# Re-timing of the side work (LRU, retention, memory norm, cross-attention) against the weight stream, and the entry to the K projection

A Trainium2 kernel in raw Bass, reviewed for correctness before it was run.

## The reference

~~~python
import jax, jax.numpy as jnp
from jax import lax
import numpy as np
D_MODEL = 2048
BATCH = 1
SEQ = 256
DEPTH = 1
MEM_LEN = 256
NORM_EPS = 1e-6
SWA_Q_HEADS = 16
SWA_KV_HEADS = 4
SWA_HEAD_DIM = 64
SWA_WINDOW = 128
SWA_BLOCK = 128
SWA_Q_W = SWA_Q_HEADS * SWA_HEAD_DIM
SWA_KV_W = SWA_KV_HEADS * SWA_HEAD_DIM
RET_HEADS = 8
RET_HEAD_DIM = 128
RET_CHUNK = 128
RET_W = RET_HEADS * RET_HEAD_DIM
RET_ROPE_BASE = 10000.0
LRU_WIDTH = 1024
LRU_BLOCKS = 8
LRU_BLOCK_DIM = LRU_WIDTH // LRU_BLOCKS
LRU_CONV = 4
LRU_C = 8.0
N_BRANCH = 3
BRANCH_W = 1024
IN_SPLIT_SIZES = (SWA_Q_W, SWA_KV_W, SWA_KV_W,
                  RET_W, RET_W, RET_W, RET_W,
                  LRU_WIDTH, LRU_WIDTH,
                  D_MODEL, D_MODEL, D_MODEL)
IN_W = sum(IN_SPLIT_SIZES)
XATTN_HEADS = 4
XATTN_HEAD_DIM = D_MODEL // XATTN_HEADS
FFN_DIM = 5504
FFN_CONV = 3
kernel_name = "hybrid_swa_retention_rglru_convffn_trunk"
def rms_norm(x, g):
    x32 = x.astype(jnp.float32)
    y = x32 * lax.rsqrt(jnp.mean(x32 * x32, axis=-1, keepdims=True) + NORM_EPS)
    return (y * g.astype(jnp.float32)).astype(x.dtype)
def causal_dwconv(x, w, b):
    width = w.shape[0]
    y = lax.conv_general_dilated(
        x, w[:, None, :].astype(x.dtype), window_strides=(1,), padding=[(width - 1, 0)],
        dimension_numbers=("NWC", "WIO", "NWC"), feature_group_count=x.shape[-1])
    return y + b.astype(x.dtype)
def sliding_window_attention(q, k, v, sinks):
    b, s, hq, dh = q.shape
    hkv = k.shape[2]
    g = hq // hkv
    nb = s // SWA_BLOCK
    qb = q.reshape(b, nb, SWA_BLOCK, hkv, g, dh)
    kb = k.reshape(b, nb, SWA_BLOCK, hkv, dh)
    vb = v.reshape(b, nb, SWA_BLOCK, hkv, dh)
    def with_prev(t):
        prev = jnp.pad(t, ((0, 0), (1, 0), (0, 0), (0, 0), (0, 0)))[:, :-1]
        return jnp.concatenate([prev, t], axis=2)
    kw = with_prev(kb)
    vw = with_prev(vb)
    scores = jnp.einsum("bnqhgd,bnkhd->bnhgqk", qb, kw).astype(jnp.float32) * (dh ** -0.5)
    blk = jnp.arange(nb)[:, None] * SWA_BLOCK
    q_pos = blk + jnp.arange(SWA_BLOCK)[None, :]
    k_pos = blk - SWA_BLOCK + jnp.arange(2 * SWA_BLOCK)[None, :]
    rel = q_pos[:, :, None] - k_pos[:, None, :]
    allowed = (rel >= 0) & (rel < SWA_WINDOW) & (k_pos[:, None, :] >= 0)
    scores = jnp.where(allowed[None, :, None, None], scores, -jnp.inf)
    sink = sinks.astype(jnp.float32).reshape(hkv, g)[None, None, :, :, None, None]
    m = jnp.maximum(jnp.max(scores, axis=-1, keepdims=True), sink)
    p = jnp.exp(scores - m)
    probs = p / (jnp.sum(p, axis=-1, keepdims=True) + jnp.exp(sink - m))
    out = jnp.einsum("bnhgqk,bnkhd->bnqhgd", probs.astype(v.dtype), vw)
    return out.reshape(b, s, hq * dh)
def rotate(t, cos, sin):
    t1, t2 = jnp.split(t, 2, axis=-1)
    return jnp.concatenate([t1 * cos - t2 * sin, t1 * sin + t2 * cos], axis=-1)
def retention(q, k, v):
    b, s, h, d = q.shape
    nc = s // RET_CHUNK
    log_gamma = jnp.log1p(-jnp.exp2(-5.0 - jnp.arange(h, dtype=jnp.float32)))
    qc = q.reshape(b, nc, RET_CHUNK, h, d)
    kc = k.reshape(b, nc, RET_CHUNK, h, d)
    vc = v.reshape(b, nc, RET_CHUNK, h, d)
    idx = jnp.arange(RET_CHUNK, dtype=jnp.float32)
    diff = idx[:, None] - idx[None, :]
    intra_decay = jnp.where(diff[None] >= 0,
                            jnp.exp(jnp.maximum(diff, 0.0)[None] * log_gamma[:, None, None]), 0.0)
    scores = jnp.einsum("bnqhd,bnkhd->bnhqk", qc, kc) * intra_decay[None, None]
    intra = jnp.einsum("bnhqk,bnkhd->bnqhd", scores, vc)
    k_decay = jnp.exp((RET_CHUNK - 1.0 - idx)[:, None] * log_gamma[None, :])
    q_decay = jnp.exp((idx + 1.0)[:, None] * log_gamma[None, :])
    chunk_kv = jnp.einsum("bnkhd,bnkhe->nbhde", kc * k_decay[:, :, None], vc)
    chunk_decay = jnp.exp(RET_CHUNK * log_gamma)[None, :, None, None]
    def step(state, kv):
        return state * chunk_decay + kv, state
    _, prev_states = lax.scan(step, jnp.zeros((b, h, d, d), jnp.float32), chunk_kv)
    inter = jnp.einsum("bnqhd,nbhde->bnqhe", qc * q_decay[:, :, None], prev_states)
    return (intra + inter).reshape(b, s, h, d)
def head_group_norm(y):
    mu = jnp.mean(y, axis=-1, keepdims=True)
    yc = y - mu
    return yc * lax.rsqrt(jnp.mean(yc * yc, axis=-1, keepdims=True) + NORM_EPS)
def rg_lru(x, w_a, b_a, w_x, b_x, lam):
    b, s, w = x.shape
    xb = x.reshape(b, s, LRU_BLOCKS, LRU_BLOCK_DIM)
    gate_r = jax.nn.sigmoid(jnp.einsum("bsnd,nde->bsne", xb, w_a).reshape(b, s, w) + b_a)
    gate_i = jax.nn.sigmoid(jnp.einsum("bsnd,nde->bsne", xb, w_x).reshape(b, s, w) + b_x)
    log_a = -LRU_C * gate_r.astype(jnp.float32) * jax.nn.softplus(-lam.astype(jnp.float32))
    a = jnp.exp(log_a)
    u = jnp.sqrt(-jnp.expm1(2.0 * log_a)) * (gate_i * x).astype(jnp.float32)
    def combine(left, right):
        a_l, b_l = left
        a_r, b_r = right
        return a_l * a_r, a_r * b_l + b_r
    _, hs = lax.associative_scan(combine, (a, u), axis=1)
    return hs.astype(x.dtype)
def hybrid_mixer(h, w_in, attn_sinks, lru_conv_w, lru_conv_b, lru_wa, lru_ba, lru_wx, lru_bx,
                 lru_lambda, w_branch, w_out):
    b, s, _ = h.shape
    proj = h @ w_in
    parts = []
    off = 0
    for size in IN_SPLIT_SIZES:
        parts.append(proj[..., off:off + size])
        off += size
    q_a, k_a, v_a, q_r, k_r, v_r, g_r, x_c, y_c, gate_a, gate_b, gate_c = parts
    o_a = sliding_window_attention(q_a.reshape(b, s, SWA_Q_HEADS, SWA_HEAD_DIM),
                                   k_a.reshape(b, s, SWA_KV_HEADS, SWA_HEAD_DIM),
                                   v_a.reshape(b, s, SWA_KV_HEADS, SWA_HEAD_DIM), attn_sinks)
    theta = RET_ROPE_BASE ** (-jnp.linspace(0.0, 1.0, RET_HEAD_DIM // 2, dtype=jnp.float32))
    ang = jnp.arange(s, dtype=jnp.float32)[:, None] * theta[None, :]
    cos = jnp.cos(ang)[:, None, :]
    sin = jnp.sin(ang)[:, None, :]
    qr = rotate(q_r.astype(jnp.float32).reshape(b, s, RET_HEADS, RET_HEAD_DIM), cos, sin)
    kr = rotate(k_r.astype(jnp.float32).reshape(b, s, RET_HEADS, RET_HEAD_DIM), cos, sin) * (RET_HEAD_DIM ** -0.5)
    vr = v_r.astype(jnp.float32).reshape(b, s, RET_HEADS, RET_HEAD_DIM)
    y_ret = head_group_norm(retention(qr, kr, vr)).reshape(b, s, RET_W).astype(h.dtype)
    o_b = jax.nn.silu(g_r) * y_ret
    xc = causal_dwconv(x_c, lru_conv_w, lru_conv_b)
    o_c = rg_lru(xc, lru_wa, lru_ba, lru_wx, lru_bx, lru_lambda) * jax.nn.gelu(y_c)
    merged = (jax.nn.sigmoid(gate_a) * (o_a @ w_branch[0])
              + jax.nn.sigmoid(gate_b) * (o_b @ w_branch[1])
              + jax.nn.sigmoid(gate_c) * (o_c @ w_branch[2]))
    return merged @ w_out
def memory_cross_attention(h, mem_n, wq, wkv, wo):
    b, s, _ = h.shape
    m = mem_n.shape[1]
    q = (h @ wq).reshape(b, s, XATTN_HEADS, XATTN_HEAD_DIM)
    kv = mem_n @ wkv
    k = kv[..., :D_MODEL].reshape(b, m, XATTN_HEADS, XATTN_HEAD_DIM)
    v = kv[..., D_MODEL:].reshape(b, m, XATTN_HEADS, XATTN_HEAD_DIM)
    scores = jnp.einsum("bshd,bmhd->bhsm", q, k).astype(jnp.float32) * (XATTN_HEAD_DIM ** -0.5)
    p = jax.nn.softmax(scores, axis=-1).astype(v.dtype)
    o = jnp.einsum("bhsm,bmhd->bshd", p, v).reshape(b, s, D_MODEL)
    return o @ wo
def conv_ffn(h, w_up, conv_w, conv_b, w_down):
    gate = causal_dwconv(h @ w_up[:, :FFN_DIM], conv_w, conv_b)
    val = h @ w_up[:, FFN_DIM:]
    return (jax.nn.silu(gate) * val) @ w_down
def setup_inputs(seed: int = 0) -> dict:
    key = jax.random.key(seed)
    ks = jax.random.split(key, 28)
    f32 = jnp.float32
    L = DEPTH
    def dense(k, shape, fan_in):
        return jax.random.normal(k, shape, f32) * (fan_in ** -0.5)
    def gain(k, shape):
        return 1.0 + 0.02 * jax.random.normal(k, shape, f32)
    def small(k, shape, scale=0.02):
        return scale * jax.random.normal(k, shape, f32)
    a_pow = jax.random.uniform(ks[10], (L, LRU_WIDTH), f32, 0.9, 0.999)
    a_base = a_pow ** (1.0 / LRU_C)
    lru_lambda = jnp.log(a_base) - jnp.log1p(-a_base)
    return {
        "x": jax.random.normal(ks[0], (BATCH, SEQ, D_MODEL), f32),
        "mem": jax.random.normal(ks[1], (BATCH, MEM_LEN, D_MODEL), f32),
        "mem_norm_g": gain(ks[2], (D_MODEL,)),
        "norm_mix_g": gain(ks[3], (L, D_MODEL)),
        "w_in": dense(ks[4], (L, D_MODEL, IN_W), D_MODEL),
        "attn_sinks": small(ks[5], (L, SWA_Q_HEADS), 0.5),
        "lru_conv_w": dense(ks[6], (L, LRU_CONV, LRU_WIDTH), LRU_CONV),
        "lru_conv_b": small(ks[7], (L, LRU_WIDTH)),
        "lru_wa": dense(ks[8], (L, LRU_BLOCKS, LRU_BLOCK_DIM, LRU_BLOCK_DIM), LRU_BLOCK_DIM),
        "lru_ba": small(ks[9], (L, LRU_WIDTH), 0.1),
        "lru_wx": dense(ks[11], (L, LRU_BLOCKS, LRU_BLOCK_DIM, LRU_BLOCK_DIM), LRU_BLOCK_DIM),
        "lru_bx": small(ks[12], (L, LRU_WIDTH), 0.1),
        "lru_lambda": lru_lambda,
        "w_branch": dense(ks[13], (L, N_BRANCH, BRANCH_W, D_MODEL), BRANCH_W),
        "w_out": dense(ks[14], (L, D_MODEL, D_MODEL), D_MODEL),
        "norm_xattn_g": gain(ks[15], (L, D_MODEL)),
        "xattn_wq": dense(ks[16], (L, D_MODEL, D_MODEL), D_MODEL),
        "xattn_wkv": dense(ks[17], (L, D_MODEL, 2 * D_MODEL), D_MODEL),
        "xattn_wo": dense(ks[18], (L, D_MODEL, D_MODEL), D_MODEL),
        "norm_ffn_g": gain(ks[19], (L, D_MODEL)),
        "ffn_w_up": dense(ks[20], (L, D_MODEL, 2 * FFN_DIM), D_MODEL),
        "ffn_conv_w": dense(ks[21], (L, FFN_CONV, FFN_DIM), FFN_CONV),
        "ffn_conv_b": small(ks[22], (L, FFN_DIM)),
        "ffn_w_down": dense(ks[23], (L, FFN_DIM, D_MODEL), FFN_DIM),
        "final_norm_g": gain(ks[24], (D_MODEL,)),
    }
def reference(x, mem, mem_norm_g, norm_mix_g, w_in, attn_sinks, lru_conv_w, lru_conv_b, lru_wa,
              lru_ba, lru_wx, lru_bx, lru_lambda, w_branch, w_out, norm_xattn_g, xattn_wq,
              xattn_wkv, xattn_wo, norm_ffn_g, ffn_w_up, ffn_conv_w, ffn_conv_b, ffn_w_down,
              final_norm_g):
    mem_n = rms_norm(mem, mem_norm_g)
    for l in range(DEPTH):
        x = x + hybrid_mixer(rms_norm(x, norm_mix_g[l]), w_in[l], attn_sinks[l], lru_conv_w[l],
                             lru_conv_b[l], lru_wa[l], lru_ba[l], lru_wx[l], lru_bx[l],
                             lru_lambda[l], w_branch[l], w_out[l])
        x = x + memory_cross_attention(rms_norm(x, norm_xattn_g[l]), mem_n, xattn_wq[l],
                                       xattn_wkv[l], xattn_wo[l])
        x = x + conv_ffn(rms_norm(x, norm_ffn_g[l]), ffn_w_up[l], ffn_conv_w[l], ffn_conv_b[l],
                         ffn_w_down[l])
    return rms_norm(x, final_norm_g)
_drawn_inputs = setup_inputs
def setup_inputs(seed=0):
    import zlib
    import numpy as np
    out = dict(_drawn_inputs(seed))
    spreads = {}
    factors = {'mem_norm_g': 8.0,
     'norm_mix_g': 3.755,
     'attn_sinks': 8.0,
     'lru_ba': 8.0,
     'lru_bx': 8.0,
     'norm_xattn_g': 8.0,
     'norm_ffn_g': 4.096,
     'ffn_conv_b': 5.89,
     'final_norm_g': 2.839}
    for name, (base, spread) in spreads.items():
        noise = np.random.default_rng([zlib.crc32(name.encode()), seed]).standard_normal(out[name].shape)
        drawn = base * np.exp(spread * noise) if base else spread * noise
        out[name] = __import__('jax').numpy.asarray(drawn.astype(out[name].dtype))
    for name, factor in factors.items():
        out[name] = (out[name] * factor).astype(out[name].dtype)
    return out
~~~

## The kernel before

This version passed the check below.

Parts that the change does not touch are left out, as marked.

~~~python
from contextlib import ExitStack
import numpy as np
import concourse.bass as bass
from concourse import mybir
P = 128
D = 2048
T = 256
KT = D // P
MEM = 256
EPS = 1e-6
BW = 1024
BT = BW // P
SWA_HEADS, SWA_KV, SWA_D = 16, 4, 64
RET_HEADS, RET_D = 8, 128
X_HEADS, X_D = 4, 512
F = 5504
FT = F // P
RING = 4
UT = 8
UW = UT * P
DOWN_K = [2] * 8 + [1] * 5 + [2] * 11
assert sum(DOWN_K) == FT and len(DOWN_K) % RING == 0
DOWN_BLOCKS = D // 512
G_CH = 26 * 2 // RING
G_VA = 1
G_RET = 8 * 8 // RING
G_BR = KT * 3 // RING
G_SQ = 4 * 8 // RING
G_UP = FT * 4 // RING
# ... lines 30 to 39 left out
G_DOWN = len(DOWN_K) // RING
FULL_ROWS = G0_DOWN * RING * P
DOWN_ROWS = FT * P
V_MEM, V_MIX, V_X, V_FFN = 0, 16, 32, 48
V_CW, V_CB, V_BA, V_BX, V_LAM = 64, 96, 104, 112, 120
V_FW, V_FB = 128, 128 + 3 * FT
NV = V_FB + FT
C_ID, C_COS, C_SIN, C_PREV, C_DIAG = 0, 128, 256, 384, 512
NC_ = 640
NDEC = 3 * P
GELU_1 = 2.0 * 0.7978845608028654
GELU_3 = GELU_1 * 0.044715
RSQRT_SEED = 0x5F3759DF
# ... lines 53 to 68 left out
def trunk_kernel(nc, x_d, mem_d, stream_d, down_d, vecs_d, sinks_d, lru_w_d, final_g_d, consts_d, decay_d, out_d):
    f32, f32r, i32 = mybir.dt.float32, mybir.dt.float32r, mybir.dt.int32
    ALU, ACT, AX = mybir.AluOpType, mybir.ActivationFunctionType, mybir.AxisListType
    KB = 256
    ctx = ExitStack()
    with ctx:
        def sb(name, shape, dt=f32):
            return ctx.enter_context(nc.sbuf_tensor(name, shape, dt))
        def sem(name):
            return ctx.enter_context(nc.semaphore(name))
# ... lines 79 to 93 left out
        def at(kib, name, shape, dt=f32):
            with ExitStack() as tmp:
                if kib:
                    tmp.enter_context(nc.sbuf_tensor(name + "_below", [P, int(kib * KB)], f32))
                return tmp.enter_context(nc.sbuf_tensor(name, shape, dt))
# ... lines 99 to 135 left out
        bank = [ctx.enter_context(nc.psum_tensor(f"bank{b}", [P, 512], f32)) for b in range(8)]
# ... lines 137 to 161 left out
        NORM = [(xr, xn, xT, V_MIX), (memr, memr, memT, V_MEM), (x1, x1n, xT, V_X), (x1, x2n, xT, V_FFN),
                (x1, None, None, None)]
        NB = KT // 2
        ALONE = (0, 3)
        XN_DVE, XN_ACT = (0, 2, 6, 10), (0, None, None, 2)
        def norm_bank(which, b):
            return bank[2 + b % 6] if which in ALONE else bank[4 + b % 4]
        P_CH = 0
        P_VA = 26
        P_RET = P_VA + 2
        P_BR = P_RET + 16
        P_OUT = P_BR + 3 * 2 * KT
        P_K = P_OUT + 8
        P_Q = P_K + KT
        P_V = P_Q + KT
        P_O = P_V + 8
        P_UP = P_O + 8
        P_DOWN = P_UP + 2 * FT
        B_VA, B_RET, B_OUT, B_V, B_O, B_DOWN = 0, 1, 9, 13, 17, 21
        def swa_groups():
            for big in range(2):
                for half in range(2):
                    yield big, half, 0, 4 * big, 4
                    yield big, half, 1, 4 * big, 2
                    yield big, half, 1, 4 * big + 2, 2
        SWA = list(swa_groups())
        LRU_PERIOD = 7
        RET_PERIOD = 5
        RET_FROM = 4
        SWA_FROM = 60
        def down_width(s):
            return DOWN_K[s] * 512
        @block.sync
        def _(sp_eng):
            def load(g, s):
                sp_eng.dma_start(raw[:, s, :], stream_d[bass.ds((g * RING + s) * P, P), :]).then_inc(raw_loaded[s], 16)
            for b in range(4):
                sp_eng.dma_start(xr[:, :, b * 512:(b + 1) * 512],
# ... lines 200 to 222 left out
        def _(pool):
# ... lines 224 to 227 left out
            pool.dma_start(decay[:, :, :], decay_d).then_inc(dec_loaded, 16)
            for h in range(RET_HEADS):
                c = h * P
                lo_half = ret[:, :, 0:2, c:c + 64].rearrange("p t k c -> p k t c")
# ... lines 232 to 234 left out
                if h == 0:
                    pool.wait_ge(prod_free, P_BR)
                if h >= 1:
                    pool.wait_ge(r_rot, 2 * h)
# ... lines 239 to 249 left out
                pool.tensor_tensor(ret_y[:, h % 2, 1, :, :], ret_y[:, h % 2, 1, :, :], gate, ALU.add).then_inc(r_sg, 1)
            pool.wait_ge(r_lo, RET_HEADS)
            pool.dma_start(x1[:, :, :], x_d.rearrange("(t p) d -> p t d", p=P)).then_inc(x1_loaded, 16)
            pool.wait_ge(prod_free, P_OUT)
            pool.dma_start(memr[:, :, :], mem_d.rearrange("(t p) d -> p t d", p=P)).then_inc(mem_loaded, 16)
            pool.wait_ge(prod_free, P_UP)
            pool.dma_start(gfin[:, :], final_g_d[None, :].broadcast_to([P, D])).then_inc(gf_loaded, 16)
        @block.scalar
        def _(act):
            step = Steps(act, act_step)
            def hi_split(g, s, width=UW, first=False):
# ... lines 261 to 263 left out
                act.activation(whi[:, s, 0:width], raw[:, s, 0:width], ACT.Copy).then_inc(hi_ready, 1)
            def stage(g0, body_groups, iters, evac=None, first=0, side=None, after=None):
                def body(i):
                    for u in range(RING * body_groups):
# ... lines 268 to 277 left out
                else:
                    with act.Fori(first, iters) as i:
                        body(i)
            def squares(which, b, p0=None):
                for t in range(2):
                    if p0 is not None:
                        act.wait_ge(prod_free, b * 2 + (p0 + 1 + t))
                    src = NORM[which][0][:, t, b * 512:(b + 1) * 512]
                    if which or b or t:
                        act.wait_ge(n_sq, b * 2 + (8 * which + t))
                    act.activation(junk[:, :], src, ACT.Square, accum_out=ss[:, which, t, b:b + 1]).then_inc(n_sq, 1)
            def norm_scale(which, b):
# ... lines 290 to 294 left out
                ins.then_inc(n_xn_act, 1)
            def norm_hi(which, b):
                _, _, outT, g = NORM[which]
                act.wait_ge(n_tr, NB * which + b + 1)
                for k in (2 * b, 2 * b + 1):
                    ins = act.activation(outT[:, k, 0:T], norm_bank(which, b)[:, (k % 2) * T:(k % 2) * T + T],
# ... lines 301 to 317 left out
            def lru_gates(n):
                tr, ti, a, th, y2 = (lru_t[:, n % 2, j, :] for j in (1, 2, 3, 4, 5))
                if n == 0:
                    act.wait_ge(lru_consts, 1)
                    act.wait_ge(prod_free, P_VA)
                if n >= 2:
                    act.wait_ge(l_done, n - 1)
                act.activation(y2, chT[:, BT + n, :], ACT.Square).then_inc(l_sig, 1)
                act.wait_ge(l_ps, n + 1)
                act.activation(tr, bank[4 + n % 2][:, 0:T], ACT.Tanh, scale=0.5, bias=sp[:, 6, n:n + 1])
# ... lines 328 to 360 left out
                n = u // 4
                if u % 4 == 0 and 1 <= n <= len(SWA):
                    swa_copy(n - 1)
                if u % 4 == 2 and n < len(SWA):
                    swa_exp(n)
                if u in (25, 49):
                    swa_hi(u // 24 - 1)
            def ret_side(u):
                n = u // LRU_PERIOD
                if n < BT and u % LRU_PERIOD == 2:
                    lru_gates(n)
                if n < BT and u % LRU_PERIOD == 5:
                    lru_root(n)
                if u >= SWA_FROM:
                    swa_side(u - SWA_FROM)
            stage(G0_RET, 2, 8, side=ret_side)
            def gate_evac(b):
                def evac(i, u):
                    if u % 3 == 2:
                        n = u // 3
                        act.wait_ge(g_sum, i * 4 + (KT * b + n + 1))
# ... lines 382 to 384 left out
            def retention_side(u):
                if u < 0:
                    return
                h, phase = u // RET_PERIOD, u % RET_PERIOD
                if h < RET_HEADS and phase == 0:
                    act.wait_ge(r_tr, h + 1)
                    if h >= 2:
                        act.wait_ge(r_sc, h - 1)
                    act.activation(qkT[:, h % 2, :], bank[4][:, :], ACT.Copy).then_inc(r_qkT, 1)
                    if h >= 2:
                        act.wait_ge(r_o, h - 1)
                    act.activation(ret_y[:, h % 2, 0, :, :], ret[:, :, 3, h * P:(h + 1) * P],
                                   ACT.Tanh, scale=0.5).then_inc(r_silu, 1)
                if 1 <= h <= RET_HEADS and phase == 1:
                    act.wait_ge(r_otr, h)
                    act.activation(obT[:, h - 1, 0:T], bank[7][:, 0:T], ACT.Copy, scale=0.5).then_inc(r_hi, 1)
            stage(G0_BR, 3, 4, gate_evac(0), side=lambda u: swa_side(u + 64 - SWA_FROM))
            stage(G0_BR + G_BR, 3, 4, gate_evac(1), side=lambda u: retention_side(u - RET_FROM))
            stage(G0_BR + 2 * G_BR, 3, 4, gate_evac(2))
            def mem_side(u):
                if u in (5, 6):
                    if u == 5:
                        act.wait_ge(mem_loaded, 16)
                    squares(1, 2 * (u - 5))
                    squares(1, 2 * (u - 5) + 1)
                if 11 <= u < 11 + NB:
                    norm_hi(1, u - 11)
            stage(G0_OUT, 2, 4, side=mem_side)
            def x1_side(u):
                if u < 4:
                    act.wait_ge(prod_free, P_K)
                    squares(2, u)
                if 8 <= u < 8 + NB:
                    norm_hi(2, u - 8)
            stage(G0_K, 1, 4, side=x1_side)
            stage(G0_K, 1, 8, first=4)
            stage(G0_Q, 1, 8)
            def x_exp_(h):
# ... lines 423 to 428 left out
                                         accum_out=stat[:, 2, 2 * h + t:2 * h + t + 1])
                act.activation(stat[:, 4, 2 * h:2 * h + 2], stat[:, 1, 2 * h:2 * h + 2], ACT.Copy).then_inc(x_exp, 1)
            def x_hi_(h):
                for j in range(2):
                    act.wait_ge(x_pv, 2 * h + j + 1)
                    act.activation(xT[:, 4 * h + 2 * j:4 * h + 2 * j + 2, 0:T],
                                   bank[6 + j][:, :].rearrange("p (a b) -> p a b", a=2), ACT.Copy).then_inc(x_hi, 1)
            def x_side(u):
                h = u // 6
                if h < X_HEADS and u % 6 == 3:
                    x_exp_(h)
                if h < X_HEADS and u % 6 == 5:
                    act.wait_ge(x_tr, h + 1)
                    act.activation(xpT[:, h, :], bank[5][:, :], ACT.Copy).then_inc(x_pT, 1)
                if u in (11, 19, 27):
                    x_hi_(u // 8 - 1)
            stage(G0_V, 2, 4, side=x_side)
            stage(G0_O, 2, 4, side=lambda u: x_hi_(3) if u == 3 else None, after=lambda i: squares(3, i, P_O))
            norm_scale(3, 2)
            norm_scale(3, 3)
            for b in range(NB):
                norm_hi(3, b)
            def ffn_evac(i, u):
                if u == 3:
# ... lines 453 to 468 left out
        def _(dve):
            step = Steps(dve, dve_step)
            def lo_split(g, s, width=UW):
                dve.wait_ge(hi_ready, g * RING + (s + 1))
                dve.tensor_tensor(wlo[:, s, 0:width], raw[:, s, 0:width], whi[:, s, 0:width].bitcast(f32),
                                  ALU.subtract).then_inc(lo_ready, 1)
            def stage(g0, body_groups, iters, evac=None, steps=0, first=0, side=None):
                def body(i):
                    for u in range(RING * body_groups):
                        if evac:
                            evac(i, u)
                        if side:
                            side(i * RING * body_groups + u)
                        lo_split(i * body_groups + (g0 + 1 + u // RING), u % RING)
                if side or iters - first == 1:
                    for i in range(first, iters):
# ... lines 485 to 511 left out
            def norm_scale(which, b):
# ... lines 513 to 518 left out
                ins.then_inc(n_xn, 1)
            def norm_lo(which, b):
                _, _, outT, g = NORM[which]
                dve.wait_ge(n_hi, NB * which + b + 1)
                for k in (2 * b, 2 * b + 1):
                    ins = dve.scalar_tensor_tensor(outT[:, k, T:2 * T], norm_bank(which, b)[:, (k % 2) * T:(k % 2) * T + T],
# ... lines 525 to 527 left out
            def sum_parts(out, from_bank):
                return dve.reduce_sum(out, from_bank[:, :].rearrange("p (a t) -> p t a", a=2), AX.X)
            def copy_channels(g0, dest):
                def evac(i, u):
                    if u >= 2:
                        dve.wait_ge(unit_used, i * 4 + (RING * g0 + u + 1))
                        sum_parts(dest(i, u - 2), bank[u - 2]).then_inc(prod_free, 1)
                return evac
            def wait_half(t, i, units, g0, b0):
                if t == 0:
                    dve.wait_ge(half0_done, i + (b0 + 1))
                else:
                    dve.wait_ge(unit_used, i * units + (RING * g0 + units))
            def copy_tokens(g0, b0, units, dest, width=512, flip=0):
                def evac(i, u):
                    if u == units - 1:
                        for t in range(2):
                            wait_half(t, i, units, g0, b0)
                            dve.tensor_copy(dest(i, t), bank[2 * ((i + flip) % 2) + t][:, 0:width]).then_inc(prod_free, 1)
                return evac
            norm_rstd(0)
# ... lines 549 to 606 left out
            def lru_input(n):
# ... lines 608 to 610 left out
                step.wait()
                dve.tensor_tensor(q, q, chT[:, BT + n, :], ALU.mult).then_inc(l_q, 1)
                dve.wait_ge(l_sig, 2 * n + 2)
                step.did(dve.tensor_tensor(y2, a, a, ALU.mult))
# ... lines 615 to 675 left out
                    swa_mask(n)
                if n < len(SWA) and u % 4 == 2:
                    swa_normalise(n)
                if u in (26, 50):
                    swa_lo(u // 24 - 1)
            def ret_side(u):
                n = u // LRU_PERIOD
                if n < BT and u % LRU_PERIOD == 0:
                    lru_conv(n)
                if n < BT and u % LRU_PERIOD == 3:
                    lru_input(n)
                if n < BT and u % LRU_PERIOD == 6:
                    lru_scan(n)
                if u >= SWA_FROM:
                    swa_side(u - SWA_FROM)
            def ret_evac(i, u):
                if u == 7:
                    for t in range(2):
                        wait_half(t, i, 8, G0_RET, B_RET)
                        dve.tensor_copy(ret[:, t, i // 2, (i % 2) * 512:(i % 2) * 512 + 512],
                                        bank[2 * (i % 2) + t][:, :]).then_inc(prod_free, 1)
            stage(G0_RET, 2, 8, ret_evac, side=ret_side)
            def ret_stats(h):
# ... lines 699 to 714 left out
                dve.wait_ge(r_sg, 2 * h + 2)
                if h >= 2:
                    dve.wait_ge(r_otr, h - 1)
                dve.tensor_tensor(ret_y[:, h % 2, 3, :, :], ret_y[:, h % 2, 2, :, :], ret_y[:, h % 2, 1, :, :],
                                  ALU.mult).then_inc(r_o, 1)
            def retention_side(u):
                if u < 0:
                    return
                h, phase = u // RET_PERIOD, u % RET_PERIOD
                if 1 <= h <= RET_HEADS and phase == 1:
                    dve.wait_ge(r_hi, h)
                    dve.scalar_tensor_tensor(obT[:, h - 1, T:2 * T], bank[7][:, 0:T], 0.5,
                                             obT[:, h - 1, 0:T].bitcast(f32), ALU.mult, ALU.subtract).then_inc(r_lo, 1)
                if h < RET_HEADS and phase == 1:
                    if h == 0:
                        dve.wait_ge(dec_loaded, 16)
                    dve.wait_ge(r_sc, h + 1)
                    if h >= 2:
                        dve.wait_ge(r_y, h - 1)
                    dve.tensor_tensor(sT[:, h % 2, :], bank[5][:, 0:NDEC], decay[:, h, :], ALU.mult).then_inc(r_sT, 1)
                if h < RET_HEADS and phase == 3:
                    ret_stats(h)
            def merge_evac(b):
                def evac(i, u):
                    n = u // 3
                    if u % 3 == 1:
                        dve.wait_ge(unit_used, i * 12 + (RING * (G0_BR + G_BR * b) + u + 1))
                        dve.wait_ge(prod_free, i * 8 + (P_BR + 2 * KT * b + 2 * n - 2))
                        sum_parts(br_t[:, n % 2, 0, :], bank[2 * n % 4]).then_inc(g_sum, 1)
                    if u % 3 != 2:
# ... lines 745 to 752 left out
                    if b == 0:
                        dve.scalar_tensor_tensor(mrg, tanh, 1.0, part, ALU.add, ALU.mult).then_inc(prod_free, 2)
                        return
                    step.did(dve.scalar_tensor_tensor(term, tanh, 1.0, part, ALU.add, ALU.mult))
                    step.wait()
                    if b == 1:
                        dve.tensor_tensor(mrg, mrg, term, ALU.add).then_inc(prod_free, 2)
                        return
                    total = part
# ... lines 762 to 766 left out
                    step.wait()
                    dve.scalar_tensor_tensor(lo, total, 0.5, hi.bitcast(f32), ALU.mult, ALU.subtract).then_inc(prod_free, 2)
                return evac
            stage(G0_BR, 3, 4, merge_evac(0), side=lambda u: swa_side(u + 64 - SWA_FROM))
            stage(G0_BR + G_BR, 3, 4, merge_evac(1), side=lambda u: retention_side(u - RET_FROM))
            stage(G0_BR + 2 * G_BR, 3, 4, merge_evac(2), 16)
            def add_tokens(g0, b0, flip):
                def evac(i, u):
                    if u == 7:
                        for t in range(2):
                            wait_half(t, i, 8, g0, b0)
                            dst = x1[:, t, i * 512:(i + 1) * 512]
                            dve.tensor_tensor(dst, dst, bank[2 * ((i + flip) % 2) + t][:, :],
                                              ALU.add).then_inc(prod_free, 1)
                return evac
            dve.wait_ge(x1_loaded, 16)
            def mem_side(u):
                if u == 8:
                    norm_rstd(1)
                if 9 <= u < 13:
                    norm_scale(1, u - 9)
                if 12 <= u < 12 + NB:
                    norm_lo(1, u - 12)
            stage(G0_OUT, 2, 4, add_tokens(G0_OUT, B_OUT, 0), side=mem_side)
            def x1_side(u):
                if u == 4:
                    norm_rstd(2)
                if 5 <= u < 9:
                    norm_scale(2, u - 5)
                if 9 <= u < 16:
                    norm_lo(2, u - 9)
                if u == 15:
                    norm_lo(2, 7)
            def to_kT(i, j):
                return kT[:, bass.ds(i * 2 + j, 1), :].rearrange("p a b -> p (a b)")
            stage(G0_K, 1, 4, copy_channels(G0_K, to_kT), side=x1_side)
            stage(G0_K, 1, 8, copy_channels(G0_K, to_kT), first=4)
            stage(G0_Q, 1, 8, copy_channels(G0_Q, lambda i, j: (
                qT[:, bass.ds(i * 2 + j, 1), :].rearrange("p a b -> p (a b)"))))
            def x_lo_(h):
# ... lines 807 to 811 left out
            def x_side(u):
                h = u // 6
                cols = slice(2 * h, 2 * h + 2)
                if h < X_HEADS and u % 6 == 1:
                    dve.wait_ge(x_sc, h + 1)
                    step.did(dve.reduce_max(stat[:, 0, cols], bank[4][:, :].rearrange("p (a b) -> p a b", a=2), AX.X))
                    step.wait()
                    dve.tensor_scalar(stat[:, 1, cols], stat[:, 0, cols], -(X_D ** -0.5), None,
                                      ALU.mult).then_inc(x_max, 1)
                if h < X_HEADS and u % 6 == 4:
                    dve.wait_ge(x_exp, h + 1)
                    step.did(dve.reciprocal(stat[:, 3, cols], stat[:, 2, cols]))
                    step.wait()
                    for t in range(2):
                        part = xp[:, h % 2, t * MEM:(t + 1) * MEM]
                        ins = dve.tensor_scalar(part, part, stat[:, 3, 2 * h + t:2 * h + t + 1], None, ALU.mult)
                    ins.then_inc(x_p, 1)
                if u in (12, 20, 28):
                    x_lo_(u // 8 - 1)
            stage(G0_V, 2, 4, copy_tokens(G0_V, B_V, 8, lambda i, t: v[:, t, i * 512:(i + 1) * 512], flip=1),
                  side=x_side)
            stage(G0_O, 2, 4, add_tokens(G0_O, B_O, 1), side=lambda u: x_lo_(3) if u == 4 else None)
            norm_rstd(3)
            norm_scale(3, 0)
            norm_scale(3, 1)
            for b in range(NB):
                norm_lo(3, b)
            def ffn_evac(i, u):
                conv, tanh, gate, value = (ffn_t[:, j, :] for j in range(4))
                if u == 2:
                    dve.wait_ge(unit_used, i * 4 + (RING * G0_UP + 3))
                    step.wait()
                    sum_parts(gate, bank[0]).then_inc(prod_free, 1)
                    dve.wait_ge(prod_free, i * 2 + (P_UP + 1))
                    w = [vecs[:, bass.ds(i + (V_FW + FT * j), 1)] for j in range(3)]
                    step.did(dve.tensor_scalar(conv, gate, w[2], vecs[:, bass.ds(i + V_FB, 1)], ALU.mult, ALU.add))
# ... lines 848 to 853 left out
                if u == 3:
                    dve.wait_ge(f_tanh, i + 1)
                    step.did(dve.scalar_tensor_tensor(gate, tanh, 1.0, conv, ALU.add, ALU.mult))
                    dve.wait_ge(unit_used, i * 4 + (RING * G0_UP + 4))
                    sum_parts(value, bank[1]).then_inc(prod_free, 1)
                    dve.wait_ge(prod_free, i * 2 + (P_UP + 2))
                    step.wait()
                    step.did(dve.scalar_tensor_tensor(value, gate, 0.5, value, ALU.mult, ALU.mult))
# ... lines 862 to 870 left out
            def times_gain(c):
                if c < DOWN_BLOCKS - 1:
                    dve.wait_ge(n_sq, 8 * 4 + 2 * (c + 1))
                dve.wait_ge(prod_free, P_DOWN + 2 * (c + 1))
                for t in range(2):
                    src = x1[:, t, c * 512:(c + 1) * 512]
                    dst = src if c < DOWN_BLOCKS - 1 else y_last[:, t, :]
                    step.did(dve.tensor_tensor(dst, src, gfin[:, c * 512:(c + 1) * 512], ALU.mult))
            def down(c, last):
                for u in range(len(DOWN_K)):
                    if u == len(DOWN_K) - 1:
                        for t in range(2):
                            wait_half(t, c, len(DOWN_K), G0_DOWN, B_DOWN)
                            dst = x1[:, t, c * 512:(c + 1) * 512]
                            dve.tensor_tensor(dst, dst, bank[2 * ((c + 1) % 2) + t][:, :],
                                              ALU.add).then_inc(prod_free, 1)
                        if last:
                            times_gain(c)
# ... lines 889 to 901 left out
        def _(pe):
# ... lines 903 to 919 left out
                        hi_x, lo_x = X[:, k, t * P:(t + 1) * P], X[:, k, T + t * P:T + (t + 1) * P]
                        for n, (x_, w_) in enumerate(((hi_x, whi), (hi_x, wlo), (lo_x, whi))):
                            ins = pe.matmul(bank[pair + t][:, 0:width], x_, w_[:, s, c],
                                            start=first and b == 0 and n == 0, stop=last and b == nk - 1 and n == 2)
                    if last and t == 0:
                        ins.then_inc(half0_done, 1)
                    if first and t == 0:
                        yield
                ins.then_inc(unit_used, 1)
            def channel_stage(g0, p0, pairs, X, first=0, before=None):
                def body(i):
                    for u in range(RING):
                        half, j = divmod(u, 2)
                        if half == 0 and (p0 or not before):
                            pe.wait_ge(prod_free, i * 2 + (p0 + j - 1))
                        if before:
                            before(4 * i + u)
                        channel_unit(i + g0, u, X, UT * half, bank[j], half == 0, half == 1)
                if before:
                    for i in range(first, pairs):
                        body(i)
                else:
                    with pe.Fori(first, pairs) as i:
                        body(i)
            def token_block(g, p, X, ks, width, pair=0, before=None):
                k0 = 0
                pe.wait_ge(prod_free, p - 3)
                for u, nk in enumerate(ks):
                    if before:
                        before(u)
                    for _ in token_unit(g + u // RING, u % RING, X, k0, nk, width, u == 0, u == len(ks) - 1,
                                        pair):
                        pe.wait_ge(prod_free, p - 2)
                    k0 += nk
            def token_stage(g0, p0, blocks, X, ks=(2,) * 8, width=512, first=0, flip=0, before=None,
                            in_loop=None):
                if before:
                    for i in range(first, blocks):
                        token_block(i * (len(ks) // RING) + g0, i * 2 + p0, X, ks, width, 2 * ((i + flip) % 2),
                                    lambda u, i=i: before(i * len(ks) + u))
                else:
                    with pe.Fori(first // 2, blocks // 2) as i:
                        for j in range(2):
                            token_block(i * (len(ks) // RING * 2) + (g0 + j * (len(ks) // RING)), i * 4 + (p0 + 2 * j),
                                        X, ks, width, 2 * ((j + flip) % 2), in_loop)
            def norm_transpose(which, b):
                _, xn_, _, _ = NORM[which]
                if which in ALONE and b >= NB // 2:
                    pe.wait_ge(n_xn_act, XN_ACT[which] + b // 2 - 1)
                else:
                    pe.wait_ge(n_xn, XN_DVE[which] + b // 2 + 1)
                banks = 6 if which in ALONE else 4
                if b >= banks:
                    pe.wait_ge(n_lo, NB * which + b + 1 - banks)
                for k in (2 * b, 2 * b + 1):
                    for t in range(2):
# ... lines 976 to 979 left out
            def norm_side(which):
                def side(u):
                    for b in ((0, 1, 2, 3, 4, 5), (6, 7), (), ())[u]:
                        norm_transpose(which, b)
                    if u in (0, 2):
                        pe.wait_ge(n_lo, NB * which + NB // 2 * (u // 2 + 1))
                return side
            channel_stage(0, P_CH, 1, xT, before=norm_side(0))
# ... lines 988 to 999 left out
            def swa_scores(n):
# ... lines 1001 to 1003 left out
                if n == 0:
                    pe.wait_ge(l_sig, 2 * BT)
                else:
                    pe.wait_ge(s_max, n)
                for j in range(tiles):
# ... lines 1009 to 1035 left out
                n = u // 4
                if u % 4 == 0 and 1 <= n <= len(SWA):
                    swa_transpose(n - 1)
                if u % 4 == 0 and n < len(SWA):
                    swa_scores(n)
                if u % 4 == 1 and 1 <= n <= len(SWA):
                    swa_values(n - 1)
            def ret_side(u):
                n = u // LRU_PERIOD
                if n < BT and u % LRU_PERIOD == 2:
                    lru_product(n)
                if u >= SWA_FROM:
                    swa_side(u - SWA_FROM)
            token_stage(G0_RET, P_RET, 8, xT, before=ret_side)
            def retention_side(u):
                if u < 0:
                    return
                h, phase = u // RET_PERIOD, u % RET_PERIOD
                if 1 <= h <= RET_HEADS and phase == 1:
                    pe.wait_ge(r_o, h)
                    if h >= 2:
                        pe.wait_ge(r_lo, h - 1)
                    for t in range(2):
                        ins = pe.transpose(bank[7][:, t * P:(t + 1) * P], ret_y[:, (h - 1) % 2, 3, t, :], ident)
                    ins.then_inc(r_otr, 1)
                if h >= RET_HEADS:
                    return
                if phase == 0:
                    pe.wait_ge(r_rot, 2 * h + 2)
                    if h >= 1:
                        pe.wait_ge(r_qkT, h)
                    for qk in range(2):
                        for t in range(2):
                            c = qk * T + t * P
                            ins = pe.transpose(bank[4][:, c:c + P], rot[:, h % 2, qk, t, :], ident)
                    ins.then_inc(r_tr, 1)
                if phase == 1:
                    pe.wait_ge(r_qkT, h + 1)
                    if h >= 1:
                        pe.wait_ge(r_sT, h)
                    q_, k_ = qkT[:, h % 2, 0:T], qkT[:, h % 2, T:2 * T]
                    pe.matmul(bank[5][:, 0:T], k_[:, 0:P], q_, start=True, stop=True)
                    pe.matmul(bank[5][:, T:T + P], k_[:, P:T], q_[:, P:T], start=True, stop=True).then_inc(r_sc, 1)
                if phase == 3:
                    pe.wait_ge(r_sT, h + 1)
                    if h >= 1:
                        pe.wait_ge(r_o, h)
                    v_ = ret[:, :, 2, h * P:(h + 1) * P]
                    pe.matmul(bank[6][:, 0:P], sT[:, h % 2, 0:P], v_[:, 0, :], start=True, stop=True)
                    pe.matmul(bank[6][:, P:T], sT[:, h % 2, P:T], v_[:, 0, :], start=True, stop=False)
                    pe.matmul(bank[6][:, P:T], sT[:, h % 2, T:T + P], v_[:, 1, :], start=False, stop=True).then_inc(r_y, 1)
            def branch_body(b, i, oT, before=None):
                for n in range(4):
                    p = i * 8 + (P_BR + 2 * KT * b + 2 * n)
                    g = i * 3 + (G0_BR + G_BR * b)
                    pe.wait_ge(prod_free, p - 2)
                    for j in range(3):
                        u = 3 * n + j
                        if before:
                            before(12 * i + u)
                        if j < 2:
                            channel_unit(g + u // RING, u % RING, xT, UT * j, bank[2 * n % 4], j == 0, j == 1)
                        else:
                            if before and i == 0 and n == 0:
                                pe.wait_ge(*((l_done, BT), (s_lo, 4))[b])
                            channel_unit(g + u // RING, u % RING, oT, 0, bank[(2 * n + 1) % 4], True, True)
            for i in range(4):
                branch_body(0, i, ocT, lambda u: swa_side(u + 64 - SWA_FROM))
            for i in range(4):
                branch_body(1, i, oaT, lambda u: retention_side(u - RET_FROM))
            pe.wait_ge(r_lo, RET_HEADS)
            with pe.Fori(0, 4) as i:
                branch_body(2, i, obT)
            def out_side(u):
                if u == 0:
                    pe.wait_ge(prod_free, P_OUT - 2)
                if u == 7:
                    pe.wait_ge(prod_free, P_OUT)
                if 11 <= u < 11 + NB:
                    norm_transpose(1, u - 11)
            token_stage(G0_OUT, P_OUT, 4, mT, before=out_side)
            pe.wait_ge(n_lo, 2 * NB)
            channel_stage(G0_K, P_K, 4, memT, before=lambda u: norm_transpose(2, u - 8) if 8 <= u < 8 + NB else None)
            channel_stage(G0_K, P_K, 8, memT, first=4)
            pe.wait_ge(n_lo, 3 * NB)
            channel_stage(G0_Q, P_Q, 8, xT)
            def x_scores(h):
                if h == 0:
                    pe.wait_ge(prod_free, P_V)
                else:
                    pe.wait_ge(x_exp, h)
                for t in range(2):
# ... lines 1128 to 1141 left out
            def x_values(h):
                pe.wait_ge(x_pT, h + 1)
                pe.wait_ge(prod_free, P_V + 2 * h + 2)
                for j in range(2):
                    if h >= 1:
# ... lines 1147 to 1153 left out
            def x_side(u):
                h = u // 6
                if h < X_HEADS and u % 6 == 1:
                    x_scores(h)
                if h < X_HEADS and u % 6 == 5:
                    x_transpose(h)
                if u in (10, 18, 26):
                    x_values(u // 8 - 1)
            token_stage(G0_V, P_V, 4, memT, flip=1, before=x_side)
            def o_side(u):
                if u == 0:
# ... lines 1165 to 1241 left out
INPUTS = ["x", "mem", "stream", "down", "vecs", "sinks", "lru_w", "final_g", "consts", "decay"]
def kernel(**inputs):
# ... lines 1244 to 1248 left out
    for name in INPUTS:
        arr = np.ascontiguousarray(laid[name])
        arrays[f"in_{name}"] = arr
        args.append(nc.dram_tensor(f"in_{name}", arr.shape, mybir.dt.from_np(arr.dtype), kind="ExternalInput").ap())
    out = nc.dram_tensor("out_y", (T, D), mybir.dt.float32, kind="ExternalOutput").ap()
# ... lines 1254 to 1257 left out
~~~

## The change

The kernel threads its small attention, LRU and norm steps between the units of one long weight stream. This version moves several of those steps to other unit slots, so that each engine reaches a step when its input is already there. In retention, the scores of a head now come before the transpose of the previous head's output. The first pair of the K projection also starts as soon as its own two PSUM banks are free, rather than after the whole output projection has been evacuated.

~~~diff
--- before.py
+++ after.py
@@ -186,9 +186,9 @@
                     yield big, half, 1, 4 * big + 2, 2
         SWA = list(swa_groups())
         LRU_PERIOD = 7
         RET_PERIOD = 5
-        RET_FROM = 4
+        RET_FROM = 3
         SWA_FROM = 60
         def down_width(s):
             return DOWN_K[s] * 512
         @block.sync
@@ -366,11 +366,11 @@
                 if u in (25, 49):
                     swa_hi(u // 24 - 1)
             def ret_side(u):
                 n = u // LRU_PERIOD
-                if n < BT and u % LRU_PERIOD == 2:
+                if n < BT and u % LRU_PERIOD == 3:
                     lru_gates(n)
-                if n < BT and u % LRU_PERIOD == 5:
+                if n < BT and u % LRU_PERIOD == 6:
                     lru_root(n)
                 if u >= SWA_FROM:
                     swa_side(u - SWA_FROM)
             stage(G0_RET, 2, 8, side=ret_side)
@@ -394,9 +394,9 @@
                     if h >= 2:
                         act.wait_ge(r_o, h - 1)
                     act.activation(ret_y[:, h % 2, 0, :, :], ret[:, :, 3, h * P:(h + 1) * P],
                                    ACT.Tanh, scale=0.5).then_inc(r_silu, 1)
-                if 1 <= h <= RET_HEADS and phase == 1:
+                if 1 <= h <= RET_HEADS and phase == 3:
                     act.wait_ge(r_otr, h)
                     act.activation(obT[:, h - 1, 0:T], bank[7][:, 0:T], ACT.Copy, scale=0.5).then_inc(r_hi, 1)
             stage(G0_BR, 3, 4, gate_evac(0), side=lambda u: swa_side(u + 64 - SWA_FROM))
             stage(G0_BR + G_BR, 3, 4, gate_evac(1), side=lambda u: retention_side(u - RET_FROM))
@@ -406,10 +406,10 @@
                     if u == 5:
                         act.wait_ge(mem_loaded, 16)
                     squares(1, 2 * (u - 5))
                     squares(1, 2 * (u - 5) + 1)
-                if 11 <= u < 11 + NB:
-                    norm_hi(1, u - 11)
+                if 13 <= u < 13 + NB:
+                    norm_hi(1, u - 13)
             stage(G0_OUT, 2, 4, side=mem_side)
             def x1_side(u):
                 if u < 4:
                     act.wait_ge(prod_free, P_K)
@@ -434,9 +434,9 @@
                     act.activation(xT[:, 4 * h + 2 * j:4 * h + 2 * j + 2, 0:T],
                                    bank[6 + j][:, :].rearrange("p (a b) -> p a b", a=2), ACT.Copy).then_inc(x_hi, 1)
             def x_side(u):
                 h = u // 6
-                if h < X_HEADS and u % 6 == 3:
+                if h < X_HEADS and u % 6 == 2:
                     x_exp_(h)
                 if h < X_HEADS and u % 6 == 5:
                     act.wait_ge(x_tr, h + 1)
                     act.activation(xpT[:, h, :], bank[5][:, :], ACT.Copy).then_inc(x_pT, 1)
@@ -681,9 +681,9 @@
             def ret_side(u):
                 n = u // LRU_PERIOD
                 if n < BT and u % LRU_PERIOD == 0:
                     lru_conv(n)
-                if n < BT and u % LRU_PERIOD == 3:
+                if n < BT and u % LRU_PERIOD == 4:
                     lru_input(n)
                 if n < BT and u % LRU_PERIOD == 6:
                     lru_scan(n)
                 if u >= SWA_FROM:
@@ -720,20 +720,20 @@
             def retention_side(u):
                 if u < 0:
                     return
                 h, phase = u // RET_PERIOD, u % RET_PERIOD
-                if 1 <= h <= RET_HEADS and phase == 1:
+                if 1 <= h <= RET_HEADS and phase == 3:
                     dve.wait_ge(r_hi, h)
                     dve.scalar_tensor_tensor(obT[:, h - 1, T:2 * T], bank[7][:, 0:T], 0.5,
                                              obT[:, h - 1, 0:T].bitcast(f32), ALU.mult, ALU.subtract).then_inc(r_lo, 1)
-                if h < RET_HEADS and phase == 1:
+                if h < RET_HEADS and phase == 2:
                     if h == 0:
                         dve.wait_ge(dec_loaded, 16)
                     dve.wait_ge(r_sc, h + 1)
                     if h >= 2:
                         dve.wait_ge(r_y, h - 1)
                     dve.tensor_tensor(sT[:, h % 2, :], bank[5][:, 0:NDEC], decay[:, h, :], ALU.mult).then_inc(r_sT, 1)
-                if h < RET_HEADS and phase == 3:
+                if h < RET_HEADS and phase == 4:
                     ret_stats(h)
             def merge_evac(b):
                 def evac(i, u):
                     n = u // 3
@@ -784,10 +784,10 @@
                 if u == 8:
                     norm_rstd(1)
                 if 9 <= u < 13:
                     norm_scale(1, u - 9)
-                if 12 <= u < 12 + NB:
-                    norm_lo(1, u - 12)
+                if 14 <= u < 14 + NB:
+                    norm_lo(1, u - 14)
             stage(G0_OUT, 2, 4, add_tokens(G0_OUT, B_OUT, 0), side=mem_side)
             def x1_side(u):
                 if u == 4:
                     norm_rstd(2)
@@ -817,9 +817,9 @@
                     step.did(dve.reduce_max(stat[:, 0, cols], bank[4][:, :].rearrange("p (a b) -> p a b", a=2), AX.X))
                     step.wait()
                     dve.tensor_scalar(stat[:, 1, cols], stat[:, 0, cols], -(X_D ** -0.5), None,
                                       ALU.mult).then_inc(x_max, 1)
-                if h < X_HEADS and u % 6 == 4:
+                if h < X_HEADS and u % 6 == 3:
                     dve.wait_ge(x_exp, h + 1)
                     step.did(dve.reciprocal(stat[:, 3, cols], stat[:, 2, cols]))
                     step.wait()
                     for t in range(2):
@@ -925,14 +925,14 @@
                         ins.then_inc(half0_done, 1)
                     if first and t == 0:
                         yield
                 ins.then_inc(unit_used, 1)
-            def channel_stage(g0, p0, pairs, X, first=0, before=None):
+            def channel_stage(g0, p0, pairs, X, first=0, before=None, free=0):
                 def body(i):
                     for u in range(RING):
                         half, j = divmod(u, 2)
                         if half == 0 and (p0 or not before):
-                            pe.wait_ge(prod_free, i * 2 + (p0 + j - 1))
+                            pe.wait_ge(prod_free, i * 2 + (p0 + j - 1 - free))
                         if before:
                             before(4 * i + u)
                         channel_unit(i + g0, u, X, UT * half, bank[j], half == 0, half == 1)
                 if before:
@@ -1041,18 +1041,18 @@
                 if u % 4 == 1 and 1 <= n <= len(SWA):
                     swa_values(n - 1)
             def ret_side(u):
                 n = u // LRU_PERIOD
-                if n < BT and u % LRU_PERIOD == 2:
+                if n < BT and u % LRU_PERIOD == 3:
                     lru_product(n)
                 if u >= SWA_FROM:
                     swa_side(u - SWA_FROM)
             token_stage(G0_RET, P_RET, 8, xT, before=ret_side)
             def retention_side(u):
                 if u < 0:
                     return
                 h, phase = u // RET_PERIOD, u % RET_PERIOD
-                if 1 <= h <= RET_HEADS and phase == 1:
+                if 1 <= h <= RET_HEADS and phase == 3:
                     pe.wait_ge(r_o, h)
                     if h >= 2:
                         pe.wait_ge(r_lo, h - 1)
                     for t in range(2):
@@ -1068,16 +1068,16 @@
                         for t in range(2):
                             c = qk * T + t * P
                             ins = pe.transpose(bank[4][:, c:c + P], rot[:, h % 2, qk, t, :], ident)
                     ins.then_inc(r_tr, 1)
-                if phase == 1:
+                if phase == 2:
                     pe.wait_ge(r_qkT, h + 1)
                     if h >= 1:
                         pe.wait_ge(r_sT, h)
                     q_, k_ = qkT[:, h % 2, 0:T], qkT[:, h % 2, T:2 * T]
                     pe.matmul(bank[5][:, 0:T], k_[:, 0:P], q_, start=True, stop=True)
                     pe.matmul(bank[5][:, T:T + P], k_[:, P:T], q_[:, P:T], start=True, stop=True).then_inc(r_sc, 1)
-                if phase == 3:
+                if phase == 4:
                     pe.wait_ge(r_sT, h + 1)
                     if h >= 1:
                         pe.wait_ge(r_o, h)
                     v_ = ret[:, :, 2, h * P:(h + 1) * P]
@@ -1110,13 +1110,16 @@
                 if u == 0:
                     pe.wait_ge(prod_free, P_OUT - 2)
                 if u == 7:
                     pe.wait_ge(prod_free, P_OUT)
-                if 11 <= u < 11 + NB:
-                    norm_transpose(1, u - 11)
+                if 13 <= u < 13 + NB:
+                    norm_transpose(1, u - 13)
             token_stage(G0_OUT, P_OUT, 4, mT, before=out_side)
             pe.wait_ge(n_lo, 2 * NB)
-            channel_stage(G0_K, P_K, 4, memT, before=lambda u: norm_transpose(2, u - 8) if 8 <= u < 8 + NB else None)
+            def no_side(u):
+                pass
+            channel_stage(G0_K, P_K, 1, memT, before=no_side, free=2)
+            channel_stage(G0_K, P_K, 4, memT, first=1, before=lambda u: norm_transpose(2, u - 8) if 8 <= u < 8 + NB else None)
             channel_stage(G0_K, P_K, 8, memT, first=4)
             pe.wait_ge(n_lo, 3 * NB)
             channel_stage(G0_Q, P_Q, 8, xT)
             def x_scores(h):
~~~

## The check

The check is the build for the chip, then a run in the instruction-level simulator with its race detector on. The run must end, and the outputs must be finite and agree with the reference within bounds. The ways it can end:

A. it passes
B. a data race: two accesses to the same memory (SBUF, PSUM or DRAM) that nothing orders, a PSUM bank conflict among them
C. a semaphore race: a wait that different increments can meet, or an increment or clear that is not ordered with a wait and can change what the wait sees
D. deadlock or hang: instructions wait on each other for ever, whether the build finds the cycle, the simulator stops, or the run times out
E. NaN or inf turns up in an output or on the way
F. wrong values: finite, but they differ from the reference by more than the check allows
G. a read of memory that was never written or still holds another tile's data, or an access out of bounds
H. the build refuses the kernel: no space, an operand or instruction that the hardware rules do not allow, or a check of the builder such as low-precision accumulation
I. the chip stops the program with an error

## The review, before the run

**Slack between engines.** DVE runs `evac`, `side`, then `lo_split` for group `g0 + 1`, so at slot u it splits the weights of unit u+4. DVE or ACT at slot u may therefore wait on PE's `before(u)`. PE's `before(u)` may safely wait on DVE work of slot u-1 or earlier, because an `evac` at slot u can wait for unit u itself. Every move is tested against this.

**K entry, `free=2` (least trusted place).** OUT makes eight `prod_free` increments, two per block, and `P_K = P_OUT + 8`.
- Block i uses banks `2 * (i % 2) + t`. Block 2 holds banks 0 and 1, and block 3 holds banks 2 and 3.
- Bank 0 is released at P_OUT+5 = P_K-3 and bank 1 at P_OUT+6 = P_K-2.
- The new wait `p0 + j - 1 - free` gives P_K-3 for j=0 and P_K-2 for j=1, which is exact.
- K touches only banks 0 and 1, so DVE can still read banks 2 and 3 of block 3.
- Pair 1 runs with `first=1` and default `free`, so it waits P_K+1 and P_K+2, pair 0's own evacuations.
- `memT` is covered by `pe.wait_ge(n_lo, 2 * NB)`. The x1 squares keep their own `prod_free, P_K` wait.
- PE may now raise `unit_used` past block 3's value before DVE looks. The waits are ≥ and PE alone raises it in the code shown.
- Units 0–3 had no transposes in the old lambda, so `no_side` drops nothing.

**Retention start.** PE waits `s_lo` 4 at unit 2 of the second branch. With `RET_FROM = 3` the first transpose into bank 4 is in `before(3)`, just after that wait. A start at 2 would have been unsafe if that wait were all that orders PE after the SWA reads of bank 4. ACT's copy waits `r_tr`, so it inherits the order.

**Retention order.** Head h has these slots:
- transposes 3+5h
- scores and `sT` 5+5h
- output transpose, hi and lo of h-1 at 6+5h
- values and stats 7+5h

PE's output transpose waits `r_o` h, from DVE slot 2+5h. Values wait `r_sT` h+1, from slot 5+5h. Both are at least two slots back. DVE now does `sT(h)` before `lo(h-1)`, and PE does scores before the transpose, so the swap is consistent and makes no cycle.

Reuse guards still name the right counts:
- bank 4 by `r_qkT` h
- bank 5 by `r_sT` h
- bank 6 by `r_o` h
- bank 7 by `r_lo` h-1
- `sT` by `r_y` h-1
- `qkT` by `r_sc` h-1
- `ret_y[..., 3]` by `r_otr` h-1

The tail for h=8, phase 3 falls at unit 46 of 48 on all three engines, so `r_lo` reaches 8. It is still the last link before the pool's x1 load.

**LRU.** Product and gates are at 7n+3, input at 7n+4, root and scan at 7n+6. Program order on each engine is unchanged. Scan and root share a slot, but root needs only input, two slots earlier, so DVE waiting on ACT there is no cycle. The last slot is 55, before SWA at 60. The DVE evacuations at units 39 and 55 wait for units that do not depend on those steps.

**Memory norm.** PE and ACT are at 13+b, DVE at 14+b, ending at 21 of 32 units. Scales finish at 12. For b≥4, PE at 13+b waits on `norm_lo(1, b-4)` at 10+b, the same gap of three as before. Banks 4–7 are otherwise idle there.

**Cross-attention.** The chain is max 6h+1, exp 6h+2, normalise 6h+3, transpose 6h+5. At h=1 the max shares DVE slot 7 with an evacuation of unit 7. That unit needs only `x_exp` 1, from ACT slot 2. At h=2 the normalise shares slot 15 with an evacuation, and the transpose at 17 follows. Order on each engine is unchanged.

**Numerics and shapes.** No operand, dtype, shape or accumulation flag changes. No new DVE dependency arises without `step`.

**Residue.** The hidden bodies of `lru_root`, `x_exp_`, `ret_stats` and the pool loop could hold a wait that assumes an old slot. Their order on each engine is kept, which makes that unlikely.

Chances: A 91%, B 3%, C 1%, D 3%, E 0.5%, F 0.5%, G 0.5%, H 0.3%, I 0.2%.

Forecast: A

## The result

The version passed the check.

## Which parts matter

Each of these was run through the same check:

- the change without its part at lines 190 to 398 (from `RET_FROM = 4`) of the kernel before: passed the check
- the change without its part at lines 410 to 685 (from `if 11 <= u < 11 + NB:`) of the kernel before: passed the check
- the change without its part at lines 934 to 1054 (from `pe.wait_ge(prod_free, i * 2 + (p0 + j - 1))`) of the kernel before: passed the check

## Why

**No single set of slots is required.** The full version passed. So did three versions that each left out one part, which mixes old and new slots across engines. In the versions run, the semaphores kept the data in order; a slot decides when a step is tried, and a badly chosen one can still deadlock or drop a step, as shown below.

**K entry.** The OUT stage makes two `prod_free` increments per block, for blocks 0 to 3, and `P_K = P_OUT + 8`.
- Block 2 uses banks 0 and 1 and brings the count to P_OUT+5 and P_OUT+6, which are P_K-3 and P_K-2.
- `pe.wait_ge(prod_free, i * 2 + (p0 + j - 1 - free))` with i=0 and `free=2` waits for exactly these values, for j=0 and j=1.
- PE then writes banks 0 and 1 while DVE may still read banks 2 and 3 of block 3. The Trainium skill's PSUM page reports different banks as clean.

Two slips would weaken or break this; neither was run. With `free=3`, j=0 would wait P_OUT+4, one short of bank 0's release. What would remain is DVE's program order: it evacuates block 2 at slot 23 and splits the weights of K's first unit at slot 28, which covers bank 0 if PE waits for that split (the unit's body is not printed in full). With `free=2` on all four pairs, pair 1 would wait only P_K-1 for j=0, although pair 0's evacuation of bank 0 is P_K+1. The separate one-pair call prevents that.

The run without the part at lines 934 to 1054 restores the old wait expression, so it does not test the early entry. The full run and the other two do.

**Retention tail.** The stage has 48 units, 0 to 47. The last output transpose, hi and lo (h=8, phase 3) fall at 3+43=46. `pe.wait_ge(r_lo, RET_HEADS)` comes after the stage and needs all eight. The run without the part at lines 190 to 398 keeps `RET_FROM = 4`, so on PE and DVE that step falls at 47, the last unit, and it passed. One slot later it would never be traced, and PE would wait for ever (not run).

**Retention order.** DVE runs `evac` before `side`, and `merge_evac` at `u % 3 == 1` waits for unit u itself. A PE step before unit u must therefore not wait on DVE side work of such a slot u.
- Values at 7+5h wait `r_sT`, which DVE gives at 5+5h.
- The output transpose at 6+5h waits `r_o` h, which DVE gives at 2+5h.

Had the values of head 1 stood in slot 10 beside `sT`, PE would have stopped before unit 10. DVE's evacuation of unit 10, which stands ahead of `sT`, would have waited for that unit: a deadlock (not run).

DVE now forms `sT(h)` before `lo(h-1)`, and PE forms the scores before the output transpose. The run without lines 934 to 1054 left PE's output transpose at phase 1, ahead of the scores, and still passed. `r_lo`, `r_o` and `r_sT` guard these steps in either order.

**ACT ahead of its producer.** Without the part at lines 410 to 685, ACT tries `norm_hi` at 11+b while PE transposes at 13+b. Without lines 190 to 398, `lru_gates` is tried at 7n+2 while the product is at 7n+3. Both passed: ACT waits on `n_tr` or `l_ps`, and PE can still advance.

**Memory norm.** PE at 13+b with b≥4 waits on `norm_lo(1, b-4)`, which DVE does at 10+b, three slots earlier. That gap is unchanged.

**Not settled.** The bodies of `swa_lo`, `lru_root` and `x_exp_` are not printed in full. Whether `RET_FROM = 2` would fail was not run. The parts with DVE's retention, norm and cross-attention slots were not left out separately. No time was measured.

## On a chip

The passes do not show that the new slots shorten the run on a chip, since no timing is shown. For the overlap opened at the K entry, PE writing banks 0 and 1 while VectorE reads banks 2 and 3, the Trainium skill's PSUM page reports accesses to different banks as running clean; a chip run of this kernel is not shown.

## The review in hindsight

The forecast was right. The deciding step was the count at the K entry: "Bank 0 is released at P_OUT+5 = P_K-3 and bank 1 at P_OUT+6 = P_K-2", set against the wait for j=0 and j=1, together with the note that pair 1 falls back to the default `free`.

The rule that PE may wait on DVE work of slot u-1 or earlier, because an `evac` can wait for unit u, was then set against the moves and supports the forecast of no deadlock; the review itself left the unprinted bodies open. The tail at unit 46 of 48 was counted too.

One statement goes further than the printed code: "A start at 2 would have been unsafe." It takes PE's wait for `s_lo` 4 as the only order on bank 4, but the first transposes also wait `r_rot` 2, which the pool raises only behind its own wait for `s_lo` 4, so that order would hold with a start at 2 as well.

## What to carry to other kernels

When a wait is loosened so that a stage starts early, count which increment releases each bank the first trip touches. Check that later trips keep the stricter wait.

When side steps move between slots of a loop, check that the last step still falls inside the trip range, since a final wait may need its increment. Check also that no step before unit u waits on another engine's work placed behind a wait for unit u. If semaphores carry the data order, mixed old and new slots can still pass, as three runs here did.
